# A change to a kernel

A Trainium2 kernel in Tile. Each change is traced through the code before it is run; then its result is given, and at the end why.

## The inputs

From the reference program:

~~~python
D_MODEL = 1024
BATCH = 1
SEQ = 256
DEPTH = 2
HEAD_DIM = 64
ROPE_DIM = HEAD_DIM // 4
ROPE_THETA = 500000.0
NORM_EPS = 1e-6
NEG_INF = -1e30
FORCE_SCORE = 1e6
MOBA_HEADS = D_MODEL // (2 * HEAD_DIM)
MOBA_BLOCK = 256
MOBA_TOPK = 3
MOBA_QCHUNK = 32
DIFF_HEADS = D_MODEL // (4 * HEAD_DIM)
DIFF_VDIM = 2 * HEAD_DIM
DIFF_QCHUNK = 128
MOBA_W = MOBA_HEADS * HEAD_DIM
DIFF_QK_W = DIFF_HEADS * 2 * HEAD_DIM
DIFF_V_W = DIFF_HEADS * DIFF_VDIM
EVEN_IN = 3 * MOBA_W + 2 * DIFF_QK_W + DIFF_V_W
EVEN_MIX = MOBA_W + DIFF_V_W
NSA_HEADS = D_MODEL // HEAD_DIM
NSA_GROUP = 4
NSA_KV_HEADS = NSA_HEADS // NSA_GROUP
CMP_BLOCK = 32
CMP_STRIDE = 16
CMP_HIDDEN = 256
SLC_BLOCK = 64
SLC_TOPN = 16
WINDOW = 512
NSA_QCHUNK = 16
NSA_Q_W = NSA_HEADS * HEAD_DIM
NSA_KV_W = NSA_KV_HEADS * HEAD_DIM
ODD_IN = NSA_Q_W + 6 * NSA_KV_W + 3 * NSA_HEADS
ODD_MIX = NSA_Q_W
MOE_GROUPS = 4
MOE_PER_GROUP = 4
MOE_EXPERTS = MOE_GROUPS * MOE_PER_GROUP
MOE_TOPK = 2
MOE_FF = 256
DEPTH_2 = 1
def setup_inputs(seed=0):
    out = dict(first_inputs(seed))
    for name, value in second_inputs(seed + 1).items():
        if name != "x":
            out[name + "_2"] = value
    return out
def setup_inputs(seed=0):
    import zlib
    import numpy as np
    out = dict(_drawn_inputs(seed))
    spreads = {}
    factors = {'norm1_g': 8.0,
     'norm2_g': 3.541,
     'ev_lambda': 8.0,
     'ev_subln_g': 6.379,
     'od_cmp_pos': 5.244,
     'od_cmp_b1': 8.0,
     'od_cmp_b2': 27.39,
     'moe_bg': 6.619,
     'moe_be': 8.0,
     'b_mod_2': 3.979,
     'conv_b_2': 5.006,
     'd_skip_2': 5.72,
     'ssd_norm_w_2': 6.205,
     'forget_b_2': 25.776,
     'b_router_group_2': 18.442,
     'b_router_expert_2': 56.318,
     'ln2_b_2': 2.822}
    for name, (base, spread) in spreads.items():
        noise = np.random.default_rng([zlib.crc32(name.encode()), seed]).standard_normal(out[name].shape)
        drawn = base * np.exp(spread * noise) if base else spread * noise
        out[name] = jnp.asarray(drawn.astype(out[name].dtype))
    for name, factor in factors.items():
        out[name] = (out[name] * factor).astype(out[name].dtype)
    return out
~~~

## The kernel

This version passes the check below. Parts that the changes do not touch are left out, as marked.

~~~python
import math
from contextlib import ExitStack, contextmanager
import concourse.bass as bass
import concourse.tile as tile
from concourse import mybir
from concourse.masks import make_identity
from concourse._compat import with_exitstack
F32 = mybir.dt.float32
F32R = mybir.dt.float32r
BF16 = mybir.dt.bfloat16
I32 = mybir.dt.int32
AF = mybir.ActivationFunctionType
OP = mybir.AluOpType
AX = mybir.AxisListType
ET = mybir.EngineType
P = 128
D = 1024
NT = 2
KB = D // P
HD = 64
NE = 16
CAP = 64
NEG = -1e30
NORM_EPS = 1e-6
LN_EPS = 1e-5
ALPHA = 2.0 ** 0.25
LAMBDA_INIT = 0.8 - 0.6
MORE_MAX = NT * P * 2 // (CAP + 1)
EXTRA_AT = 8
MIX_CAP = (10, 22, 34)
MOE_AT = (14, 27, 36)
LATER_AT = 12
GN = 4
NRING = 9
NLATE = 4
LATE_END = 4
GELU_C = math.sqrt(2.0 / math.pi)
@with_exitstack
def transformer_kernel(ctx: ExitStack, tc: tile.TileContext, A, out, stages=None):
    nc = tc.nc
    PE, ACT, DVE, POOL = nc.tensor, nc.scalar, nc.vector, nc.gpsimd
    def on(s):
        return stages is None or s in stages
    cp = ctx.enter_context(tc.tile_pool(name="cp", bufs=1))
    ring = ctx.enter_context(tc.tile_pool(name="ring", bufs=NRING))
    keep = ctx.enter_context(tc.tile_pool(name="keep", bufs=1))
    ps = ctx.enter_context(tc.tile_pool(name="ps", bufs=1, space=bass.MemoryType.PSUM))
    class Phase:
        pool = None
        def tile(self, *a, **k):
            return self.pool.tile(*a, **k)
    wk = Phase()
    @contextmanager
    def phase(name):
        with tc.tile_pool(name=name, bufs=1) as p:
            wk.pool = p
            yield
            wk.pool = None
    def f32(ap):
        return ap.bitcast(F32)
    def mm(o, l, r, start, stop):
        return PE.matmul(o, l, r, start=start, stop=stop, skip_group_check=True)
    def psA(name="pa"):
        return ps.tile([P, 512], F32, tag="pa", name=name, bufs=4)
    def psB(name="pb"):
        return ps.tile([P, 512], F32, tag="pb", name=name, bufs=4)
    def big(shape, dt=F32, name="big"):
        return keep.tile(shape, dt, tag="b8", name=name, bufs=5)
    def mid(shape, dt=F32, name="mid"):
        return wk.tile(shape, dt, tag="b4", name=name, bufs=NMID[0])
    def sml(shape, dt=F32, name="sml"):
        return keep.tile(shape, dt, tag="s", name=name, bufs=6)
    def row(name="row"):
        return keep.tile([P, 512], F32, tag="row", name=name, bufs=3)
    def tiny(shape, dt=F32, name="tiny"):
        return keep.tile(shape, dt, tag="tiny", name=name, bufs=20)
    NMID, NPR = [4], [3]
    late = [0]
    def rtile(name):
        if late[0]:
            late[0] += 1
            if (late[0] - 2) % (NRING + NLATE) >= NRING:
                return wk.tile([P, 2048], F32, tag="w2", name=name, bufs=NLATE)
        return ring.tile([P, 2048], F32, tag="w", name=name)
    def wtile(src, a, b, name="w"):
        step = 2048 // b
        out = []
        for a0 in range(0, a, step):
            n = min(step, a - a0)
            v = rtile(name)[:, :n * b].rearrange("p (a b) -> p a b", b=b)
            nc.sync.dma_start(v, src[:, a0:a0 + n])
            out += [v[:, j] for j in range(n)]
        return out
    ident = cp.tile([P, P], F32, name="ident")
    make_identity(nc, ident)
    identb = cp.tile([P, P], BF16, name="identb")
# ... lines 97 to 99 left out
    maskq = cp.tile([P, P], BF16, name="maskq")
    DVE.tensor_scalar(maskq, diff, 0.0, NEG, op0=OP.is_gt, op1=OP.mult)
    maskt = cp.tile([P, P], BF16, name="maskt")
    DVE.tensor_scalar(maskt, diff, 0.0, NEG, op0=OP.is_lt, op1=OP.mult)
    uinc = cp.tile([P, P], F32, name="uinc")
    DVE.tensor_scalar(uinc, diff, 0.0, None, op0=OP.is_ge)
    ustr = cp.tile([P, P], BF16, name="ustr")
    DVE.tensor_scalar(ustr, diff, 0.0, None, op0=OP.is_gt)
    ones = cp.tile([P, P], F32, name="ones")
    DVE.memset(ones, 1.0)
    mhalf = cp.tile([P, 1], F32, name="mhalf")
    DVE.memset(mhalf, -0.5)
    onesb = cp.tile([P, P], BF16, name="onesb")
    DVE.memset(onesb, 1.0)
    iota_c = cp.tile([P, CAP], F32, name="iota_c")
    POOL.iota(iota_c, pattern=[[1, CAP]], base=0, channel_multiplier=0, allow_small_or_imprecise_dtypes=True)
    iota_e = cp.tile([P, NE], F32, name="iota_e")
    POOL.iota(iota_e, pattern=[[1, NE]], base=0, channel_multiplier=0, allow_small_or_imprecise_dtypes=True)
    more = NT * P // CAP - 1
    iota_x = cp.tile([P, NE, more], F32, name="iota_x")
    POOL.iota(iota_x, pattern=[[-more, NE], [-1, more]], base=NE * more, channel_multiplier=0,
              allow_small_or_imprecise_dtypes=True)
    thr = cp.tile([P, NE, more], F32, name="thr")
    POOL.iota(thr, pattern=[[0, NE], [CAP, more]], base=CAP, channel_multiplier=0,
              allow_small_or_imprecise_dtypes=True)
    rank4 = cp.tile([P, 4], F32, name="rank4")
    POOL.iota(rank4, pattern=[[-1, 4]], base=4, channel_multiplier=0, allow_small_or_imprecise_dtypes=True)
    x = cp.tile([P, NT, D], F32, name="x")
    cT = {}
    def load_c(key, q):
        r = tiny([P, KB], name="craw" + key)
        q.dma_start(r, A[key].rearrange("o (p kb) -> p (o kb)", kb=KB))
        th = tiny([P, KB], name="cth" + key)
        ACT.activation(th, r, AF.Tanh, scale=0.5)
        DVE.scalar_tensor_tensor(th, th, 1.0, r, op0=OP.add, op1=OP.mult)
        t = cp.tile([P, KB, 32], F32, name="ct" + key)
        POOL.memset(t, 0.0)
        DVE.tensor_scalar(t[:, :, 0], th, 0.5, None, op0=OP.mult)
        cT[key] = t
    load_c("c", nc.sync)
    bcol = cp.tile([P, 3, 6, KB], F32, name="bcol")
    gcol = cp.tile([P, 2, 2, KB], F32, name="gcol")
    brow = cp.tile([48, P], F32, name="brow")
    DVE.memset(brow, 0.0)
    def load_bias(l, q):
        b = A["ada_b"][l] if l < 2 else A["b_mod_2"][0]
        q.dma_start(bcol[:, l], b.rearrange("(v p kb) -> p v kb", v=6, kb=KB))
        for a in range(2):
            q.dma_start(brow[16 * l + 8 * a:16 * l + 8 * a + 8],
                        b[(3 * a + 2) * D:(3 * a + 3) * D].rearrange("(j d) -> j d", d=P))
# ... lines 150 to 154 left out
    rope = cp.tile([P, NT, 2, 16], F32, name="rope")
    nc.scalar.dma_start(rope, A["rope"].rearrange("(t p) a b -> p t a b", p=P))
    prm = cp.tile([P, P], F32, name="prm")
    convw = cp.tile([P, 80], F32, name="convw")
    subln = cp.tile([P, 1], F32, name="subln")
    wr = cp.tile([P, 3, KB, 20], F32, name="wr")
    br = cp.tile([P, 3, 20], F32, name="br")
    def load_router(l):
        for c0, c1, w, b in ((0, 4, "moe_wg", "moe_bg"), (4, 20, "moe_we", "moe_be")) if l < 2 else \
                ((0, 4, "w_router_group_2", "b_router_group_2"), (4, 20, "w_router_expert_2", "b_router_expert_2")):
            i = l if l < 2 else 0
            nc.sync.dma_start(wr[:, l, :, c0:c1], A[w][i].rearrange("(p kb) n -> p kb n", kb=KB))
            nc.sync.dma_start(br[:, l, c0:c1], A[b][i].partition_broadcast(P))
    def load_mix0():
        nc.sync.dma_start(subln, A["ev_subln_g"].rearrange("o p -> p o"))
        load_router(0)
        load_bias(1, nc.sync)
    def load_rest():
        load_c("c_2", nc.sync)
        load_bias(2, nc.sync)
        load_router(1)
        load_router(2)
        prm_r = sml([P, P], name="prm_r")
        POOL.memset(prm_r, 0.0)
        nc.sync.dma_start(prm_r[0:64], A["conv_w_2"][0].rearrange("j (cb p) -> (j cb) p", p=P))
        nc.sync.dma_start(prm_r[64:80], A["conv_b_2"][0].rearrange("(cb p) -> cb p", p=P))
        nc.sync.dma_start(prm_r[80:88], A["ssd_norm_w_2"][0].rearrange("(cb p) -> cb p", p=P))
        nc.sync.dma_start(prm_r[88:120], A["od_cmp_pos"][0].rearrange("k (j h) d -> (k j) (h d)", h=2))
        nc.sync.dma_start(prm_r[121:122, 0:64], A["od_cmp_b2"][0, 0:1])
        nc.sync.dma_start(prm_r[121:122, 64:128], A["od_cmp_b2"][0, 0:1])
        pp = psB("pprm")
        PE.transpose(pp[:, :P], prm_r, ident)
        DVE.tensor_copy(prm, pp[:, :P])
        DVE.tensor_scalar(convw, prm[:, 0:80], 0.5, None, op0=OP.mult)
    tasks = []
    def ada_w(l):
        return A["ada_w"][l] if l < 2 else A["w_mod_2"][0]
    def gemv(l, v, hf):
        c0 = v * D + hf * 512
        wt = wtile(ada_w(l)[:, c0:c0 + 512].rearrange("(p kb) n -> p kb n", kb=KB), KB, 512, name="wada")
        acc = row("acc")
        c = cT["c" if l < 2 else "c_2"]
        if on_pe[0]:
            p = psB("pgemv")
            for k in range(2):
                for j in range(4):
                    mm(p[32 * j:32 * j + 32], c[:, 2 * j + k], wt[2 * j + k], k == 0, k == 1)
            ACT.activation(acc, p, AF.Copy)
        else:
            DVE.tensor_scalar(acc, wt[0], c[:, 0, 0:1], None, op0=OP.mult)
            for kb in range(1, KB):
                DVE.scalar_tensor_tensor(acc, wt[kb], c[:, kb, 0:1], acc, op0=OP.mult, op1=OP.add)
        return acc
    def mod_cols(l, v, name, finish):
        t = cp.tile([P, KB], F32, name="mc" + name)
        def half(hf):
            acc = gemv(l, v, hf).rearrange("q (p kb) -> q kb p", kb=KB)
            p = psB("pmod")
            s = slice(64 * hf, 64 * hf + 64)
            for kb in range(KB):
                mm(p[s, kb:kb + 1], acc[:, kb], ones[:, 0:1], True, True)
            finish(t[s], p[s, :KB], s)
        for hf in range(2):
            tasks.append(lambda hf=hf: half(hf))
        return t
    def mod_shift(l, v, name):
        return mod_cols(l, v, name, lambda o, p, s: DVE.tensor_add(o, p, bcol[s, l, v]))
    def mod_scale(l, v, i, name):
        def finish(o, p, s):
            DVE.scalar_tensor_tensor(o, p, 1.0, bcol[s, l, v], op0=OP.add, op1=OP.add)
            if l < 2:
                DVE.tensor_mul(o, o, gcol[s, i, l])
        return mod_cols(l, v, name, finish)
    def mod_gate(l, v, name, plus):
        out_ = {}
        def half(hf):
            if hf == 0:
                out_["g"] = keep.tile([P, D], F32, tag="gate", name="gate" + name, bufs=2)
            acc = gemv(l, v, hf)
            p = psB("pgate")
            s = slice(hf * 512, (hf + 1) * 512)
            r = 16 * l + 8 * ((v - 2) // 3) + 4 * hf
            mm(p, ones, acc, True, False)
            for j in range(4):
                mm(p[:, j * P:(j + 1) * P], ident[0:48, r + j:r + j + 1].to_broadcast([48, P]), brow, False, j == 3)
            ACT.activation(out_["g"][:, s], p, AF.Copy, bias=plus)
        for hf in range(2):
            tasks.append(lambda hf=hf: half(hf))
        return lambda: out_["g"]
    done = [0]
    cap = [36]
    on_pe = [True]
    def fill(n=1, pe=False):
        on_pe[0] = pe
        while n > 0 and tasks and done[0] < cap[0]:
            tasks.pop(0)()
            done[0] += 1
            n -= 1
    def fill_to(n):
        cap[0] = max(cap[0], n)
        fill(n - done[0], True)
    def pow_rstd(o, i, scale, eps):
        DVE.tensor_scalar(o, i, scale, eps, op0=OP.mult, op1=OP.add)
        POOL.tensor_tensor(o, o, mhalf[:, 0:1].to_broadcast(o.shape) if len(o.shape) == 2 else mhalf[:, 0:1, None].to_broadcast(o.shape),
                           op=OP.pow)
    def rms_stats(src):
        ss = tiny([P, NT, 2], name="ss")
        for hf in range(2):
            for t in range(NT):
                ACT.activation(row("junk"), src[:, t, hf * 512:(hf + 1) * 512], AF.Square,
                               accum_out=ss[:, t, hf:hf + 1])
        r = tiny([P, NT], name="rstd")
        DVE.tensor_add(r, ss[:, :, 0], ss[:, :, 1])
        pow_rstd(r, r, 1.0 / D, NORM_EPS)
        return r, None
    def ln_stats(src):
        mv = tiny([P, NT, 2], name="mv")
        st = [tiny([P, 2, 6], name="bn") for t in range(NT)]
        for hf in range(2):
            for t in range(NT):
                DVE.bn_stats(st[t][:, hf], src[:, t, hf * 512:(hf + 1) * 512])
        for t in range(NT):
            DVE.bn_aggr(mv[:, t], st[t])
        r = tiny([P, NT], name="rstd")
        pow_rstd(r, mv[:, :, 1], 1.0, LN_EPS)
        nb = tiny([P, NT], name="nb")
        DVE.scalar_tensor_tensor(nb, mv[:, :, 0], -1.0, r, op0=OP.mult, op1=OP.mult)
        return r, nb
    def stats(src, kind):
        return (rms_stats if kind == "rms" else ln_stats)(src)
    def normed(src, st):
        r, nb = st
        xn = big([P, NT, KB, P], name="xn")
        for t in range(NT):
# ... lines 289 to 299 left out
    def split_to(hi, lo, src, eng=None):
        ACT.activation(hi, src, AF.Copy)
        DVE.tensor_sub(lo, src, f32(hi))
    def transposed(xn, k2, ps_):
        p = ps_("ptr")
        for j in range(2):
            for t in range(NT):
                PE.transpose(p[:, j * 256 + t * P: j * 256 + (t + 1) * P], xn[:, t, 2 * k2 + j], ident)
        return p
# ... lines 309 to 327 left out
    def split_w(wv, n, name="ws"):
        hi = keep.tile([P, 512], F32R, tag="whi", name=name + "h", bufs=3)[:, :n]
        lo = keep.tile([P, 512], F32R, tag="wlo", name=name + "l", bufs=3)[:, :n]
        ACT.activation(hi, wv, AF.Copy)
        DVE.tensor_sub(lo, wv, f32(hi))
        return hi, lo
    def projA(h, src, n, kbs, k0=0):
        hi, lo = h
        wt = wtile(src[:, k0:], kbs - k0, n)
        if k0:
            wt = wtile(src[:, :k0], k0, n) + wt
        pt = [psA(f"pA{t}") for t in range(NT)]
        order = [(k0 + i) % kbs for i in range(kbs)]
        for kb in order:
            wh, wl = split_w(wt[kb], n)
            for t in range(NT):
                ts_ = slice(t * P, (t + 1) * P)
# ... lines 345 to 348 left out
    def projB(h, src, n, small=False):
        hi, lo = h
        if small:
            wv = wk.tile([P, KB, 48], F32, tag="wsm", name="wsm", bufs=1)[:, :, :n]
            for c0, s in src:
                nc.sync.dma_start(wv[:, :, c0:c0 + s.shape[2]], s)
            wt = [wv[:, kb] for kb in range(KB)]
        else:
            wt = wtile(src, KB, n)
        nb = (n + P - 1) // P
        pt = [psA(f"pB{m}")[:, :256] for m in range(nb)]
        for kb in range(KB):
            wh, wl = split_w(wt[kb], n)
            for m in range(nb):
                c = slice(m * P, min(n, (m + 1) * P))
# ... lines 364 to 367 left out
        return [pt[m][0:min(P, n - m * P)] for m in range(nb)]
    def w_cols(w, c0, n):
        return w[:, c0:c0 + n].rearrange("(p kb) n -> p kb n", kb=KB)
    def w_nat(w, c0, n):
        return w[:, c0:c0 + n].rearrange("(kb p) n -> p kb n", p=P)
    def out_proj(oT, w, kbs, evac, k0=0):
        for hf in range(2):
            pt = projA(oT, w_nat(w, hf * 512, 512), 512, kbs, k0)
            for t in range(NT):
                evac(t, hf, pt[t])
    def resid(gate_, alpha):
        def f(t, hf, p):
            gate = gate_()
            s = slice(hf * 512, (hf + 1) * 512)
            tmp = row("rtmp")
            DVE.tensor_mul(tmp, p, gate[:, s])
            if alpha == 1.0:
                (POOL if t == 0 else DVE).tensor_add(x[:, t, s], x[:, t, s], tmp)
            else:
                DVE.scalar_tensor_tensor(x[:, t, s], x[:, t, s], alpha, tmp, op0=OP.mult, op1=OP.add)
        def all_(t, hf, p):
            if t is not None:
                return f(t, hf, p)
            for hf in range(2):
                for t in range(NT):
                    f(t, hf, p[t][hf])
        return all_
    def apply_rope(v, t, nh):
        T = v[:, :nh, 0:16]
        a = wk.tile([P, 16, 16], F32, tag="ropa", name="ropa", bufs=1)[:, :nh]
        b = wk.tile([P, 16, 16], F32, tag="ropb", name="ropb", bufs=1)[:, :nh]
        cos = rope[:, t, 0][:, None, :].to_broadcast([P, nh, 16])
        nsin = rope[:, t, 1, 0:8][:, None, :].to_broadcast([P, nh, 8])
        psin = rope[:, t, 1, 8:16][:, None, :].to_broadcast([P, nh, 8])
        POOL.tensor_mul(a, T, cos)
        POOL.tensor_mul(b[:, :, 0:8], T[:, :, 8:16], nsin)
        POOL.tensor_mul(b[:, :, 8:16], T[:, :, 0:8], psin)
        POOL.tensor_add(T, a, b)
    def evac_qk(pt, dst, nh, scale, rope_n):
        for t in range(NT):
            ACT.activation(dst[:, t], pt[t][:, :nh * HD].rearrange("p (h d) -> p h d", d=HD), AF.Copy, scale=scale)
            if rope_n:
                apply_rope(dst[:, t], t, rope_n)
    def evac_v(pt, dst, n):
        for t in range(NT):
            DVE.tensor_copy(dst[:, t], pt[t][:, :n])
# ... lines 414 to 428 left out
    def softmax_pair(qa, ka, normalise=True):
        pr = wk.tile([P, 2, 384], F32, tag="pr", name="pr", bufs=NPR[0])
# ... lines 431 to 446 left out
    def scale_p(pr, h, s0, s1):
        DVE.tensor_scalar(pr[:, h, 0:P], pr[:, h, 0:P], s0, None, op0=OP.mult)
        DVE.tensor_scalar(pr[:, h, P:384], pr[:, h, P:384], s1, None, op0=OP.mult)
    evn = [0]
    def prob_T(prh):
        p = psB("ppt")
        for j in range(3):
            PE.transpose(p[:, j * P:(j + 1) * P], prh[:, j * P:(j + 1) * P], ident)
        d = wk.tile([P, 384], F32, tag="prT", name="prT", bufs=4)
        evn[0] += 1
        if evn[0] % 2:
            ACT.activation(d, p[:, :384], AF.Copy)
        else:
            DVE.tensor_copy(d, p[:, :384])
        return d
    def pv(o, v, prT, start=True, stop=True):
        mm(o[:, 0:256], v(0), prT[:, 0:256], start, False)
        mm(o[:, P:256], v(1), prT[:, 256:384], False, stop)
    def pipelined(n, start, finish, ahead):
        got = {}
        for i in range(n + ahead):
            if i < n:
                got[i] = start(i)
            if i >= ahead:
                finish(i - ahead, got.pop(i - ahead))
    def attn_heads(npair, qa, ka, v, oh, ol, i0, after=None, ahead=1):
        def start(i):
            return softmax_pair([qa(2 * i), qa(2 * i + 1)], [ka(2 * i), ka(2 * i + 1)])
        def finish(i, got):
            pr, ri = got
            if after:
                after(i)
            po = psB("po")
            for h in range(2):
                scale_p(pr, h, ri[:, 0, h:h + 1], ri[:, 1, h:h + 1])
                prT = prob_T(pr[:, h])
                pv(po[h * HD:(h + 1) * HD], lambda t, hh=2 * i + h: v(t, hh), prT)
            split_to(oh[:, i0 + i], ol[:, i0 + i], po[:, :256])
        pipelined(npair, start, finish, ahead)
    def moe(l, kind, sc, sh, W, ff, gate, alpha, need, later=None):
        fb = ff // P
        wsc = wk.tile([P, KB, 20], F32, tag="wsc", name="wsc", bufs=1)
        DVE.tensor_mul(wsc, wr[:, l], sc[:, :, None].to_broadcast([P, KB, 20]))
        p = psB("pcst")
        for kb in range(KB):
            mm(p[:, 0:20], sh[:, kb:kb + 1].to_broadcast([P, P]), wr[:, l, kb], kb == 0, kb == KB - 1)
        if kind == "ln":
            for kb in range(KB):
                mm(p[:, 32:52], ones, wsc[:, kb], kb == 0, kb == KB - 1)
        cst = wk.tile([P, 2, 20], F32, tag="cst", name="cst", bufs=1)
        DVE.tensor_add(cst[:, 0], p[:, 0:20], br[:, l])
        if kind == "ln":
            DVE.tensor_copy(cst[:, 1], p[:, 32:52])
        st = stats(x, kind)
        xT = big([P, KB, NT * P], name="xT")
        xv = x.rearrange("q t (p kb) -> q t kb p", kb=KB)
        for k2 in range(KB // 2):
            p = transposed(xv, k2, psA)
            if k2 % 2 == 0:
                ACT.activation(xT[:, 2 * k2:2 * k2 + 2], p.rearrange("p (a b) -> p a b", b=256), AF.Copy)
            else:
                DVE.tensor_copy(xT[:, 2 * k2:2 * k2 + 2], p.rearrange("p (a b) -> p a b", b=256))
        pl = psB("pl")
        for kb in range(KB):
            for t in range(NT):
                mm(pl[:, t * 32:t * 32 + 20], xT[:, kb, t * P:(t + 1) * P], wsc[:, kb], kb == 0 and t == 0,
                   kb == KB - 1)
        xn = normed(x, st)
        xh = big([P, NT, KB, P], F32R, name="xnh")
        xl = big([P, NT, KB, P], F32R, name="xnl")
        for t in range(NT):
            ACT.activation(xh[:, t], xn[:, t], AF.Copy)
            (DVE if t == 0 else POOL).tensor_sub(xl[:, t], xn[:, t], f32(xh[:, t]))
        fill_to(MOE_AT[l])
        lg = tiny([P, NT, 20], name="lg")
        r, nb = st
        for t in range(NT):
            DVE.scalar_tensor_tensor(lg[:, t], pl[:, t * 32:t * 32 + 20], r[:, t:t + 1], cst[:, 0],
                                     op0=OP.mult, op1=OP.add)
            if nb is not None:
                DVE.scalar_tensor_tensor(lg[:, t], cst[:, 1], nb[:, t:t + 1], lg[:, t], op0=OP.mult, op1=OP.add)
        def first_of(v, m, oh):
            c = tiny([P, NT, 4], name="fo")
            DVE.tensor_tensor(c, v, m[:, :, None].to_broadcast([P, NT, 4]), op=OP.is_ge)
            DVE.tensor_mul(c, c, rank4[:, None, :].to_broadcast([P, NT, 4]))
            cm = tiny([P, NT], name="fom")
            DVE.tensor_reduce(cm, c, axis=AX.X, op=OP.max)
            DVE.tensor_tensor(oh, c, cm[:, :, None].to_broadcast([P, NT, 4]), op=OP.is_equal)
        gl = lg[:, :, 0:4]
        gm = tiny([P, NT], name="gm")
        DVE.tensor_reduce(gm, gl, axis=AX.X, op=OP.max)
        goh = tiny([P, NT, 4], name="goh")
        first_of(gl, gm, goh)
        prod = tiny([P, NT, 4, 4], name="prod")
        DVE.tensor_mul(prod, lg[:, :, 4:20].rearrange("p t (g j) -> p t g j", j=4),
                       goh[:, :, :, None].to_broadcast([P, NT, 4, 4]))
        elg = tiny([P, NT, 4], name="elg")
        DVE.tensor_reduce(elg, prod.rearrange("p t g j -> p t j g"), axis=AX.X, op=OP.add)
        m1 = tiny([P, NT], name="m1")
        DVE.tensor_reduce(m1, elg, axis=AX.X, op=OP.max)
        oh1 = tiny([P, NT, 4], name="oh1")
        first_of(elg, m1, oh1)
        el2 = tiny([P, NT, 4], name="el2")
        DVE.scalar_tensor_tensor(el2, oh1, NEG, elg, op0=OP.mult, op1=OP.add)
        m2 = tiny([P, NT], name="m2")
        DVE.tensor_reduce(m2, el2, axis=AX.X, op=OP.max)
# ... lines 553 to 569 left out
        G = big([P, NT, NE * CAP], F32R, name="G")
        def slots(e0, n):
            for t in range(NT):
                DVE.tensor_tensor(G[:, t, e0 * CAP:(e0 + n) * CAP].rearrange("p (e c) -> p e c", c=CAP),
                                  iota_c[:, None, :].to_broadcast([P, n, CAP]),
                                  posm[:, t, e0:e0 + n, None].to_broadcast([P, n, CAP]), op=OP.is_equal)
        slots(0, GN)
        over = wk.tile([P, NE, more], F32, tag="over", name="over", bufs=1)
# ... lines 578 to 620 left out
        def slot_w(g, e, o, p):
            for t in range(NT):
                mm(p[0:CAP, o:o + 1], f32(g(t)), combf[:, t, e:e + 1], t == 0, t == NT - 1)
        def weights(e):
            def of(n, k):
                v = W[n][e]
                if len(v.shape) == 3:
                    v = v.rearrange("o a b -> (o a) b")
                return v.rearrange("(p k) n -> p k n", k=k)
            return [(of(n, k), k, c) for n, k, c in (("gate", KB, ff), ("up", KB, ff), ("down", fb, D))]
        def loaded(e):
            return [wtile(*a, "we") for a in weights(e)]
        def loaded_late(e):
            def one(src, k, c):
                n, have = 1024 // c, {}
                def get(i):
                    if i // n not in have:
                        v = wk.tile([P, 2048], F32, tag="w2", name="wx", bufs=NLATE)[:, :n * c]
                        v = v.rearrange("p (a b) -> p a b", b=c)
                        nc.scalar.dma_start(v, src[:, i // n * n:i // n * n + n])
                        have[i // n] = v
                    return have[i // n][:, i % n]
                return get
            return [one(*a) for a in weights(e)]
        def up_part(w, xg):
            ph = psB("ph")
            for kb in range(KB):
                mm(ph[0:64, :ff], xg(kb), w[0](kb), kb == 0, kb == KB - 1)
                mm(ph[64:128, :ff], xg(kb), w[1](kb), kb == 0, kb == KB - 1)
            return ph
        def act_part(ph, csi):
            gp, up = ph[0:64, :ff], ph[64:128, :ff]
            th = row("th")[0:CAP, :ff]
            ACT.activation(th, gp, AF.Tanh, scale=0.5)
            DVE.scalar_tensor_tensor(th, th, 1.0, gp, op0=OP.add, op1=OP.mult)
            a = wk.tile([CAP, 512], F32, tag="act", name="act", bufs=1)[:, :ff]
            DVE.scalar_tensor_tensor(a, th, csi, up, op0=OP.mult, op1=OP.mult)
            return a
        def slots_T(g):
            p = psB("pS")
            for t in range(NT):
                PE.transpose(p[0:CAP, t * P:(t + 1) * P], f32(g(t)), ident)
            S = wk.tile([P, NT * P], F32R, tag="S", name="S", bufs=3)
            ACT.activation(S[0:CAP], p[0:CAP, :256], AF.Copy)
            DVE.tensor_copy(S[CAP:P], f32(S[0:CAP]))
            return S
        def act_T(a):
            pT = psB("paT")
            av = a.rearrange("q (p f) -> q f p", f=fb)
            for f in range(fb):
                PE.transpose(pT[:, f * CAP:(f + 1) * CAP], av[:, f], ident[:CAP, :CAP])
            aT = wk.tile([P, 4 * CAP], F32, tag="aT", name="aT", bufs=2)[:, :fb * CAP]
            ACT.activation(aT, pT[:, :fb * CAP], AF.Copy)
            return aT
        def down_part(w, aT):
            py = psB("py")
            for f in range(fb):
                for hf in range(2):
                    mm(py[64 * hf:64 * hf + 64], aT[:, f * CAP:(f + 1) * CAP], w[2](f)[:, hf * 512:(hf + 1) * 512],
                       f == 0, f == fb - 1)
            y = [keep.tile([P, 512], F32R, tag=("whi", "wlo")[hf], name=f"y{hf}", bufs=3) for hf in range(2)]
            for hf in range(2):
                s, o = slice(64 * hf, 64 * hf + 64), slice(64 - 64 * hf, 128 - 64 * hf)
                ACT.activation(y[hf][s], py[s], AF.Copy)
                DVE.tensor_sub(y[hf][o], py[s], f32(y[hf][s]))
            return y
        def scatter(S, y, first, last):
            for t in range(NT):
                for hf in range(2):
                    mm(yacc[t][hf], S[:, t * P:(t + 1) * P], y[hf], first, last)
        def extra():
            top = tiny([P, 1], name="xtop")
            DVE.tensor_reduce(top, over.rearrange("p e b -> p (e b)"), axis=AX.X, op=OP.max)
            this = wk.tile([P, NE, more], F32, tag="xthis", name="xthis", bufs=1)
# ... lines 695 to 698 left out
            def pick(o, v):
                tmp = tiny([P, NE], name="xpick")
                DVE.tensor_mul(tmp, v, eoh)
                DVE.tensor_reduce(o, tmp, axis=AX.X, op=OP.add)
# ... lines 703 to 712 left out
            Gb = wk.tile([P, NT, CAP], F32R, tag="Gb", name="Gb", bufs=1)
# ... lines 714 to 732 left out
            cb = tiny([CAP, 1], name="csb")
            DVE.tensor_scalar(cb, p[0:CAP, 0:1], 0.5, None, op0=OP.mult)
            S = slots_T(lambda t: Gb[:, t])
            a = act_part(up_part(w, lambda kb: xb[:, kb]), cb)
            scatter(S, down_part(w, act_T(a)), False, False)
        cs = tiny([CAP, NE], name="cs")
        def slot_ws(e0, n):
            p = psB("pcs")
            for e in range(e0, e0 + n):
                slot_w(lambda t: G[:, t, e * CAP:(e + 1) * CAP], e, e, p)
            DVE.tensor_scalar(cs[:, e0:e0 + n], p[0:CAP, e0:e0 + n], 0.5, None, op0=OP.mult)
        xg = {0: big([P, KB, GN * CAP], name="xg")}
        for k2 in range(KB // 2):
            gather(xg[0], 0, k2)
        yacc = [[psA(f"yacc{t}{hf}") for hf in range(2)] for t in range(NT)]
        late[0] = 1
        st_ = {}
        for e in range(NE + 2):
            if e < NE:
                w = [w_.__getitem__ for w_ in loaded(e)]
                g, i = divmod(e, GN)
                ph = up_part(w, lambda kb: xg[g][:, kb, i * CAP:(i + 1) * CAP])
                if i == 0:
                    slot_ws(g * GN, GN)
                a = act_part(ph, cs[:, e:e + 1])
            if 0 <= e - 1 < NE:
                pw, aT, S = st_[e - 1]
                st_[e - 1] = S, down_part(pw, aT)
            if e < NE:
                S = slots_T(lambda t: G[:, t, e * CAP:(e + 1) * CAP])
                if e == 0:
                    slots(GN, NE - GN)
                if g + 1 < NE // GN:
                    if i == 0:
                        xg[g + 1] = big([P, KB, GN * CAP], name="xg")
                    gather(xg[g + 1], (g + 1) * GN, i)
            if e >= 2:
                S_, y = st_.pop(e - 2)
                scatter(S_, y, e == 2, e == NE + 1)
            if e < NE:
                st_[e] = w, act_T(a), S
            if e == LATE_END:
                late[0] = 0
            if e == LATER_AT and later:
                later()
            if e == EXTRA_AT:
                n = nc.values_load(nover_i[0:1, 0:1], engines=(ET.PE, ET.Activation, ET.DVE, ET.SP))
                for i in range(MORE_MAX):
                    with tc.If(n > i):
                        extra()
        fill_to(need)
        resid(gate, alpha)(None, None, yacc)
    def first_moe(l):
        moe(l, "rms", m[l]["sc2"], m[l]["sh2"],
            dict(gate=A["moe_w_gate"][l], up=A["moe_w_up"][l], down=A["moe_w_down"][l]), 256, m[l]["g2"], 1.0,
            12 * l + 12, load_rest if l == 0 else None)
    def even_mixer(h, gate):
        w = A["ev_w_in"][0]
        lp = sml([P, 4, 64], name="lp")
        nc.sync.dma_start(lp, A["ev_lambda"].partition_broadcast(P).rearrange("p o a b -> p (o a) b"))
        lpr = sml([P, 2, 64], name="lpr")
        lpv = lp.rearrange("p (a b) d -> p a b d", b=2)
        DVE.tensor_mul(lpr, lpv[:, :, 0], lpv[:, :, 1])
        le = tiny([P, 2], name="le")
        DVE.tensor_reduce(le, lpr, axis=AX.X, op=OP.add)
# ... lines 798 to 801 left out
        def proj(c):
            return projA(h, w_cols(w, c * 512, 512), 512, KB)
        def hd(T):
            return lambda n: T[64 * (n % 2):64 * (n % 2) + 64, n // 2]
        oh = big([P, KB, NT * P], F32R, name="oTh")
        ol = big([P, KB, NT * P], F32R, name="oTl")
# ... lines 808 to 810 left out
        kb = mid([P, NT, 8, HD], name="kb")
# ... lines 812 to 838 left out
        def d_start(i):
            return softmax_pair([q2(2 * i), q2(2 * i + 1)], [k2(2 * i), k2(2 * i + 1)])
# ... lines 841 to 875 left out
        va = late["va"]
        attn_heads(4, hd(late["qT"]), hd(late["kT"]), lambda t, n: va[:, t, n * HD:(n + 1) * HD], oh, ol, 0,
                   lambda i: norm_ob() if i == 0 else fill())
        fill_to(6)
        out_proj((oh, ol), A["ev_w_out"][0], KB, resid(gate, 1.0), 4)
    def odd_mixer(h, gate):
        w = A["od_w_in"][0]
        pg = projB(h, [(0, w_cols(w, 2560, 48))], 48, small=True)[0]
        gT = wk.tile([48, 256], F32, tag="gT", name="gT", bufs=1)
        ACT.activation(gT, pg, AF.Tanh, scale=0.5)
        gt = wk.tile([P, NT, 48], F32, tag="gtk", name="gtk", bufs=1)
# ... lines 887 to 891 left out
        def proj(c):
            return projA(h, w_cols(w, c * 512, 512), 512, KB)
        def dup_T(src, nh, evac):
            for i in range(0, nh, 2):
                p = psB("pdup")
                for j in range(2):
                    for t in range(NT):
                        PE.transpose(p[0:HD, j * 256 + t * P:j * 256 + (t + 1) * P], src[:, t, i + j], ident)
                evac(i, p[0:HD].rearrange("p (a b) -> p a b", b=256))
# ... lines 901 to 904 left out
        def evac_c(i, p):
            ACT.activation(kc2[0:64, i:i + 2, 0:256], p, AF.Copy)
            DVE.tensor_copy(kc2[64:128, i:i + 2, 0:255], kc2[0:64, i:i + 2, 1:256])
        dup_T(kcv, 8, evac_c)
        blk = big([P, 2, 16, 64], name="blk")
        for s in range(2):
            for g in range(4):
                src = kc2[:, 4 * s + g, 0:1]
                v = bass.AP(tensor=src.tensor, offset=src.offset, ap=[src.ap[0], [2, 16], [16, 15]])
                DVE.tensor_tensor(blk[:, s, :, g * 15:(g + 1) * 15], v,
                                  prm[:, 88 + 16 * s:104 + 16 * s, None].to_broadcast([P, 16, 15]), op=OP.add)
        w1 = [wtile(A["od_cmp_w1"][0, s].rearrange("(j p) f -> p j f", p=P), 16, 256, name="cw1")
              for s in range(2)]
        pc = psB("pcmp")
# ... lines 919 to 940 left out
        w2 = wk.tile([P, 2, 2, HD], F32, tag="cw2", name="cw2", bufs=1)
        nc.sync.dma_start(w2, A["od_cmp_w2"][0].rearrange("s (f p) e -> p s f e", p=P))
        w2d = wk.tile([P, 2, 2, HD], F32, tag="cw2d", name="cw2d", bufs=1)
# ... lines 944 to 947 left out
        kcT = wk.tile([P, 60], F32, tag="kcT", name="kcT", bufs=1)
        DVE.tensor_scalar(kcT, p[:, 0:60], prm[:, 121:122], None, op0=OP.add)
        b2v = wk.tile([16, HD], F32, tag="b2v", name="b2v", bufs=1)
        nc.sync.dma_start(b2v, A["od_cmp_b2"][0, 1].partition_broadcast(16))
        vc = wk.tile([P, 4, HD], F32, tag="vc", name="vc", bufs=1)
# ... lines 953 to 959 left out
        b2b = wk.tile([P, HD], F32, tag="b2b", name="b2b", bufs=1)
# ... lines 961 to 976 left out
            def evac_k(i, p, s=s):
                ACT.activation(kwT[0:64, i:i + 2, s], p, AF.Copy)
                DVE.tensor_copy(kwT[64:128, i:i + 2, s], kwT[0:64, i:i + 2, s])
            dup_T(kv, 4, evac_k)
            POOL.tensor_copy(vw[:, s], kv[:, :, 4:8].rearrange("p t h d -> p t (h d)"))
        cmask = wk.tile([P, NT, 15], F32, tag="cmask", name="cmask", bufs=1)
        POOL.iota(cmask, pattern=[[P, NT], [-16, 15]], base=-31, channel_multiplier=1,
                  allow_small_or_imprecise_dtypes=True)
        cval = wk.tile([P, NT], F32, tag="cval", name="cval", bufs=1)
# ... lines 986 to 988 left out
        for t in range(NT):
# ... lines 990 to 996 left out
            e = wk.tile([P, 16, 32], F32, tag="ec", name="ec", bufs=1)
# ... lines 998 to 1017 left out
        def o_start(n):
# ... lines 1019 to 1031 left out
            pr = wk.tile([P, 2, 384], F32, tag="pr", name="pr", bufs=NPR[0])
# ... lines 1033 to 1042 left out
        def o_finish(n, got):
# ... lines 1044 to 1049 left out
            for s in range(2):
                scale_p(pr, s, ri[:, 0, s:s + 1], ri[:, 1, s:s + 1])
                prT = prob_T(pr[:, s])
                pv(o, lambda t: vw[:, s, t, g * HD:(g + 1) * HD], prT, False, s == 1)
            if n % 2:
                split_to(oh[:, i], ol[:, i], po[i][:, :256])
                fill()
        pipelined(16, o_start, o_finish, 1)
        fill_to(18)
        out_proj((oh, ol), A["od_w_out"][0], KB, resid(gate, 1.0))
    OFF = [0]
    for s in (1024, 2048, 16, 512, 512, 512, 8, 1024, 1024):
        OFF.append(OFF[-1] + s)
    def hybrid_mixer(h, emit):
        w = A["w_in_2"][0]
        pd = projB(h, [(0, w_cols(w, OFF[2], 16)), (16, w_cols(w, OFF[6], 8))], 24, small=True)[0]
        bcol = wk.tile([24, 2], F32, tag="bcol", name="bcol", bufs=1)
# ... lines 1067 to 1071 left out
        def t24(nm):
            return sml([24, 256], name=nm)
# ... lines 1074 to 1087 left out
        dtn = wk.tile([P, NT, 24], F32, tag="dtn", name="dtn", bufs=1)
        DVE.tensor_copy(dtn, p[:, :48].rearrange("p (t n) -> p t n", t=NT))
        alog = wk.tile([P, 16], F32, tag="alog", name="alog", bufs=1)
        nc.sync.dma_start(alog, A["a_log_2"][0].partition_broadcast(P))
        ACT.activation(alog, alog, AF.Exp)
        a = wk.tile([P, NT, 16], F32, tag="adt", name="adt", bufs=1)
# ... lines 1094 to 1102 left out
        cum = wk.tile([P, 64], F32, tag="cum", name="cum", bufs=1)
        DVE.tensor_copy(cum, p[:, 0:64])
        nF = cum[:, 0:16].rearrange("p (t h) -> p t h", t=NT)
        toend = wk.tile([P, 3, 16], F32, tag="toend", name="toend", bufs=1)
# ... lines 1107 to 1112 left out
        def conv_block(cb, pt, dst):
            ub = wk.tile([P, 260], F32, tag="ub", name="ub", bufs=1)
            POOL.memset(ub[:, 0:3], 0.0)
            ACT.activation(ub[:, 3:259], pt, AF.Copy)
            v = sml([P, 256], name="cv")
            DVE.tensor_scalar(v, ub[:, 0:256], convw[:, cb:cb + 1], convw[:, 64 + cb:65 + cb], op0=OP.mult, op1=OP.add)
            for j in range(1, 4):
                DVE.scalar_tensor_tensor(v, ub[:, j:j + 256], convw[:, 16 * j + cb:16 * j + cb + 1], v,
                                         op0=OP.mult, op1=OP.add)
            th = sml([P, 256], name="cth")
            ACT.activation(th, v, AF.Tanh)
            DVE.scalar_tensor_tensor(dst, th, 1.0, v, op0=OP.add, op1=OP.mult)
        def conv_chunk(c):
            pts = projB(h, w_cols(w, OFF[1] + c * 512, 512), 512)
            for m, pt in enumerate(pts):
                cb = 4 * c + m
                dst = xsT[:, cb] if c < 2 else (bT if c == 2 else cTt)[:, m]
                conv_block(cb, pt, dst)
            fill()
        qk = []
        for c in range(2):
# ... lines 1134 to 1145 left out
            T = big([66, 8, 256], name=f"augT{c}")
            for i in range(0, 8, 2):
# ... lines 1148 to 1153 left out
                else:
                    DVE.tensor_copy(T[:, i:i + 2], p[:66].rearrange("p (a b) -> p a b", b=256))
            qk.append(T)
        vf = mid([P, NT, 512], name="vf")
        evac_v(projA(h, w_cols(w, OFF[5], 512), 512, KB), vf, 512)
        oh = mid([P, 4, 256], F32R, name="ofh")
        ol = mid([P, 4, 256], F32R, name="ofl")
        attn_heads(4, lambda n: qk[0][:, n], lambda n: qk[1][:, n], lambda t, n: vf[:, t, n * HD:(n + 1) * HD],
                   oh, ol, 0, lambda i: conv_chunk((2, 3, 0, 1)[i]) if i < 3 else None)
        conv_chunk(1)
        cbm = big([P, 4, 384], name="cbm")
# ... lines 1165 to 1177 left out
        dsk_r = wk.tile([P, 16], F32, tag="dskr", name="dskr", bufs=1)
        nc.sync.dma_start(dsk_r, A["d_skip_2"][0].partition_broadcast(P))
        dsk = wk.tile([P, 8], F32, tag="dsk", name="dsk", bufs=1)
        for j in range(2):
            DVE.tensor_copy(dsk[64 * j:64 * j + 64], dsk_r[64 * j:64 * j + 64, j:16:2])
        nw = wk.tile([P, 8], F32, tag="nw", name="nw", bufs=1)
        DVE.tensor_copy(nw, prm[:, 80:88])
        for b in range(8):
            py = psA("py_ssd")
            for hh in range(2):
# ... lines 1188 to 1194 left out
                dm = wk.tile([P, 384], F32, tag="prT", name="dm", bufs=4)
# ... lines 1196 to 1205 left out
        g2s = wk.tile([P, 256], F32, tag="g2s", name="g2s", bufs=1)
# ... lines 1207 to 1232 left out
        def gated_proj(oT, wo, kbs, off, evac):
            for hf in range(2):
                s = slice(hf * 512, (hf + 1) * 512)
                gt = mid([P, NT, 512], name="sig")
                pt = projA(h, w_cols(w, off + hf * 512, 512), 512, KB)
                for t in range(NT):
                    ACT.activation(gt[:, t], pt[t], AF.Tanh, scale=0.5)
                    POOL.tensor_scalar(gt[:, t], gt[:, t], 1.0, None, op0=OP.add)
                pt = projA(oT, w_nat(wo, hf * 512, 512), 512, kbs)
                for t in range(NT):
                    evac(t, s, pt[t], gt[:, t])
        def ev_att(t, s, p, gt):
            DVE.scalar_tensor_tensor(mg[:, t, s], p, 0.5, gt, op0=OP.mult, op1=OP.mult)
        def ev_ssd(t, s, p, gt):
            tmp = row("stmp")
            DVE.scalar_tensor_tensor(tmp, p, rss[:, t:t + 1], gt, op0=OP.mult, op1=OP.mult)
            DVE.tensor_add(mg[:, t, s], mg[:, t, s], tmp)
# ... lines 1250 to 1253 left out
        for i in range(0, KB, 2):
# ... lines 1255 to 1259 left out
            split_to(mh[:, i:i + 2], ml[:, i:i + 2], p.rearrange("p (a b) -> p a b", b=256))
        fill_to(30)
        out_proj((mh, ml), A["w_o_2"][0], KB, emit)
    def rows(tiles, *vs):
        for t, v in zip(tiles, vs):
            nc.sync.dma_start(t, v.partition_broadcast(P))
        return tiles
# ... lines 1267 to 1280 left out
    def ada(l):
        plus = 0.0 if l < 2 else 1.0
        return dict(sh1=mod_shift(l, 0, f"sh1{l}"), sc1=mod_scale(l, 1, 0, f"sc1{l}"),
                    g1=mod_gate(l, 2, f"g1{l}", plus), sh2=mod_shift(l, 3, f"sh2{l}"),
                    sc2=mod_scale(l, 4, 1, f"sc2{l}"), g2=mod_gate(l, 5, f"g2{l}", plus))
    m = [ada(l) for l in range(3)]
    for l in range(2):
        if l == 0 and not on("mix0"):
            load_mix0()
        if l or not on("mix0"):
            fill_to(12 * l + 4)
        if on(f"mix{l}"):
            with phase(f"mix{l}"):
                NMID[0] = (6, 4)[l]
                h = to_T(normed(x, stats(x, "rms")), m[l]["sc1"], m[l]["sh1"], None if l else lambda: fill_to(4))
                cap[0] = MIX_CAP[l]
                (even_mixer if l == 0 else odd_mixer)(h, m[l]["g1"])
        fill_to(12 * l + 10)
        if on(f"moe{l}"):
            with phase(f"moe{l}"):
                first_moe(l)
        else:
            if l == 0:
                load_rest()
            fill_to(12 * l + 12)
    if on("fin"):
        fg = big([P, D], name="fg")
        nc.sync.dma_start(fg, A["final_g"].partition_broadcast(P))
        r, _ = rms_stats(x)
        for t in range(NT):
            DVE.scalar_tensor_tensor(x[:, t], x[:, t], r[:, t:t + 1], fg, op0=OP.mult, op1=OP.mult)
    fill_to(28)
    if on("mix2"):
        with phase("mix2"):
# ... lines 1315 to 1317 left out
            deep_norm(*rows([mid([P, D], name="lng"), mid([P, D], name="lnb")], A["ln1_g_2"][0], A["ln1_b_2"][0]))
    fill_to(34)
    if on("moe2"):
        ln = []
        with phase("moe2"):
            def later():
                t = big([P, 2, D], name="lnp")
                ln.extend(rows([t[:, 0], t[:, 1]], A["ln2_g_2"][0], A["ln2_b_2"][0]))
# ... lines 1326 to 1329 left out
    else:
        fill_to(36)
        for t in range(NT):
            nc.sync.dma_start(out[0, t * P:(t + 1) * P], x[:, t])
_INS = ['x', 'c', 'norm1_g', 'norm2_g', 'final_g', 'ada_w', 'ada_b', 'ev_w_in', 'ev_w_out', 'ev_lambda',
# ... lines 1335 to 1340 left out
def rope_table():
    import numpy as np
    pos = np.arange(256, dtype=np.float32)
    inv = (np.float32(500000.0) ** (-np.arange(0, 16, 2, dtype=np.float32) / np.float32(16))).astype(np.float32)
    ang = pos[:, None] * inv[None, :]
    c, s = np.cos(ang), np.sin(ang)
    t = np.stack([np.concatenate([c, c], 1), np.concatenate([-s, s], 1)], 1)
    return np.ascontiguousarray(t.astype(np.float32))
def build(inputs, stages=None):
    import numpy as np
    import concourse.bacc as bacc
    nc = bacc.Bacc("TRN2", target_bir_lowering=False, num_devices=1)
    arrays, A = {}, {}
    for name in _INS + ["rope"]:
        a = rope_table() if name == "rope" else np.ascontiguousarray(inputs[name])
        arrays[f"in_{name}_dram"] = a
        A[name] = nc.dram_tensor(f"in_{name}_dram", a.shape, mybir.dt.from_np(a.dtype), kind="ExternalInput").ap()
    out = nc.dram_tensor("out_0_dram", (1, 256, 1024), F32, kind="ExternalOutput").ap()
    with tile.TileContext(nc) as tc:
        transformer_kernel(tc, A, out, stages)
    return nc, arrays
def kernel(**inputs):
    from concourse.bass_utils import run_bass_kernel_spmd
    nc, arrays = build(inputs)
    r = run_bass_kernel_spmd(nc, [arrays], core_ids=[0])
    return r.results[0]["out_0_dram"]
~~~

## The check

Each version is built for the chip and then run in the instruction-level simulator with its race detector on. The run must end, and the outputs must be finite and agree with the reference within bounds. A version can fail by a data race, a semaphore race, a deadlock, NaN or inf, wrong values, a read of memory that it has not written, or a refusal by the build. The simulator fills memory that was never written with NaN and refuses most reads of bytes that still belong to an earlier tile. Tile gives a tile its slot at its first write; tiles of one tag take their slots in the order in which the code first writes them, while other ready work may be reordered; a deadlock over slots is found when the kernel is built.

## Change 1, to the kernel above

~~~diff
--- before.py
+++ after.py
@@ -28,7 +28,7 @@
 MORE_MAX = NT * P * 2 // (CAP + 1)
 EXTRA_AT = 8
 MIX_CAP = (10, 22, 34)
-MOE_AT = (14, 27, 36)
+MOE_AT = (13, 25, 36)
 LATER_AT = 12
 GN = 4
 NRING = 9
@@ -189,9 +189,10 @@
     tasks = []
     def ada_w(l):
         return A["ada_w"][l] if l < 2 else A["w_mod_2"][0]
-    def gemv(l, v, hf):
+    def ada_load(l, v, hf):
         c0 = v * D + hf * 512
-        wt = wtile(ada_w(l)[:, c0:c0 + 512].rearrange("(p kb) n -> p kb n", kb=KB), KB, 512, name="wada")
+        return wtile(ada_w(l)[:, c0:c0 + 512].rearrange("(p kb) n -> p kb n", kb=KB), KB, 512, name="wada")
+    def gemv(l, wt):
         acc = row("acc")
         c = cT["c" if l < 2 else "c_2"]
         if on_pe[0]:
@@ -207,15 +208,15 @@
         return acc
     def mod_cols(l, v, name, finish):
         t = cp.tile([P, KB], F32, name="mc" + name)
-        def half(hf):
-            acc = gemv(l, v, hf).rearrange("q (p kb) -> q kb p", kb=KB)
+        def half(hf, wt):
+            acc = gemv(l, wt).rearrange("q (p kb) -> q kb p", kb=KB)
             p = psB("pmod")
             s = slice(64 * hf, 64 * hf + 64)
             for kb in range(KB):
                 mm(p[s, kb:kb + 1], acc[:, kb], ones[:, 0:1], True, True)
             finish(t[s], p[s, :KB], s)
         for hf in range(2):
-            tasks.append(lambda hf=hf: half(hf))
+            tasks.append((lambda hf=hf: ada_load(l, v, hf), lambda wt, hf=hf: half(hf, wt)))
         return t
     def mod_shift(l, v, name):
         return mod_cols(l, v, name, lambda o, p, s: DVE.tensor_add(o, p, bcol[s, l, v]))
@@ -227,10 +228,10 @@
         return mod_cols(l, v, name, finish)
     def mod_gate(l, v, name, plus):
         out_ = {}
-        def half(hf):
+        def half(hf, wt):
             if hf == 0:
                 out_["g"] = keep.tile([P, D], F32, tag="gate", name="gate" + name, bufs=2)
-            acc = gemv(l, v, hf)
+            acc = gemv(l, wt)
             p = psB("pgate")
             s = slice(hf * 512, (hf + 1) * 512)
             r = 16 * l + 8 * ((v - 2) // 3) + 4 * hf
@@ -239,7 +240,7 @@
                 mm(p[:, j * P:(j + 1) * P], ident[0:48, r + j:r + j + 1].to_broadcast([48, P]), brow, False, j == 3)
             ACT.activation(out_["g"][:, s], p, AF.Copy, bias=plus)
         for hf in range(2):
-            tasks.append(lambda hf=hf: half(hf))
+            tasks.append((lambda hf=hf: ada_load(l, v, hf), lambda wt, hf=hf: half(hf, wt)))
         return lambda: out_["g"]
     done = [0]
     cap = [36]
@@ -247,12 +248,24 @@
     def fill(n=1, pe=False):
         on_pe[0] = pe
         while n > 0 and tasks and done[0] < cap[0]:
-            tasks.pop(0)()
+            load, compute = tasks.pop(0)
+            compute(load())
             done[0] += 1
             n -= 1
     def fill_to(n):
         cap[0] = max(cap[0], n)
         fill(n - done[0], True)
+    def fill_later(n):
+        todo = []
+        while done[0] < n and tasks:
+            load, compute = tasks.pop(0)
+            todo.append((compute, load()))
+            done[0] += 1
+        def rest():
+            on_pe[0] = True
+            for compute, wt in todo:
+                compute(wt)
+        return rest
     def pow_rstd(o, i, scale, eps):
         DVE.tensor_scalar(o, i, scale, eps, op0=OP.mult, op1=OP.add)
         POOL.tensor_tensor(o, o, mhalf[:, 0:1].to_broadcast(o.shape) if len(o.shape) == 2 else mhalf[:, 0:1, None].to_broadcast(o.shape),
@@ -517,7 +530,7 @@
         for t in range(NT):
             ACT.activation(xh[:, t], xn[:, t], AF.Copy)
             (DVE if t == 0 else POOL).tensor_sub(xl[:, t], xn[:, t], f32(xh[:, t]))
-        fill_to(MOE_AT[l])
+        ada_rest = fill_later(MOE_AT[l])
         lg = tiny([P, NT, 20], name="lg")
         r, nb = st
         for t in range(NT):
@@ -762,6 +775,7 @@
                 S = slots_T(lambda t: G[:, t, e * CAP:(e + 1) * CAP])
                 if e == 0:
                     slots(GN, NE - GN)
+                    ada_rest()
                 if g + 1 < NE // GN:
                     if i == 0:
                         xg[g + 1] = big([P, KB, GN * CAP], name="xg")
~~~

### Trace

1. The diff, in order.
 - `MOE_AT` goes from (14, 27, 36) to (13, 25, 36): how many modulation tasks the MoE takes early.
 - `ada_load` is split from `gemv`. It takes ring tag "w" tiles through `wtile` and the sync DMA queue. `gemv(l, wt)` keeps tags "row" and "pb".
 - `mod_cols` and `mod_gate`: `half` gains `wt`, and tasks become (load, compute) pairs. Tags "pb" and "gate" and the `cp` columns are touched.
 - `fill` unpacks the pair. New `fill_later` loads now and returns a closure that computes.
 - `moe`: `fill_to(MOE_AT[l])` becomes `ada_rest = fill_later(MOE_AT[l])`, and `ada_rest()` runs in trip e == 0 after `slots(GN, NE - GN)`.

2. Names and closures. `lambda hf=hf: ada_load(l, v, hf)` takes l and v from the arguments of one `mod_cols` or `mod_gate` call, and binds hf as a default. `half(hf, wt)` uses l, v, name and finish from the same scope, and `gemv(l, wt)` no longer reads v or hf. In `rest`, `for compute, wt in todo` walks stored pairs, so late binding of the while loop's `compute` does not matter. Each stored wt is the list of eight views from `wtile`. The plain path is `compute(load())`, the old order except that the gate tile object is now created after the load; it is still first written by the ACT copy. Names and values agree.

3. Task counts. `ada(l)` queues twelve tasks: sh1 0-1, sc1 2-3, g1 4-5, sh2 6-7, sc2 8-9, g2 10-11. Before moe 0, `fill_to(12 * l + 10)` gives done = 10, and `cap` in mix 0 is also 10. `fill_later(13)` takes 10, 11 and 12: both g2 halves and the first half of layer 1's sh1. Before moe 1, done = 22 (cap 22, then `fill_to(22)`), and `fill_later(25)` takes 22, 23 and 24. Before moe 2, `fill_to(34)` gives 34, and 34 and 35 are taken.
 Could a later stage start short? After moe 0 done = 13; mix 1 begins with `fill_to(16)`. After moe 1 done = 25; `fill_to(28)` follows. Both reach the same counts as before. `fill_later` does not raise `cap`, but mix 1 and mix 2 set or raise it themselves before their `fill()` calls: `cap[0] = MIX_CAP[l]` in the first, `fill_to(28)` ahead of the second, whose own setting is on left-out lines. In the second, `fill_to(30)` and `fill_to(34)` still force the rest.

4. Who reads the gate and when? `resid(gate, alpha)` calls `gate_()` only inside `f`, reached from the last line of `moe`, after the loop. `ada_rest()` ran in trip 0, so `out_["g"]` exists and both halves are written. sc2 and sh2 of the layer are tasks 6 to 9, computed before `moe` was entered. Layer 1's sh1 half is read in mix 1, much later. This closes on the call in the last line.

5. Inputs of the deferred computes. Task 12 adds `bcol[s, 1, 0]`, loaded by `load_bias(1, nc.sync)` in `load_mix0`. Task 24 uses `cT["c_2"]` and `bcol[:, 2]`, both from `load_rest`, passed as `later` in moe 0 and run at e == 12. Tasks 34 and 35 use `brow` rows 40-47, from `load_bias(2)`. All writes precede the reads in trace order, so Tile orders them.

6. Ring slots, moe 0 and 1. Does holding loaded weights block the ring? An ada load is KB = 8 by 512, step 4: two tiles. Three tasks hold 6. Expert 0, with ff = 256, needs one tile for gate (step 8), one for up and one for down (fb = 2, step 2): 3 tiles. `late[0] = 1` is set before the loop, so these have (late - 2) % 13 = 0, 1, 2, all below 9 and all in the ring. That makes 6 + 3 = 9 = `NRING`. `loaded(1)` is traced after `ada_rest()`, so its slots come from released tiles. Exactly full, with no wait on a compute still to be traced.

7. Ring slots, moe 2. The weights' shapes stand on left-out lines, but `row("th")[0:CAP, :ff]` and the 4 * CAP columns of aT bound ff by 512. At 512: gate 2 tiles, up 2, down 2, so 6, plus 4 from two tasks: 10, one over 9. Is that a cycle? In order of first write, slots go to four task tiles, four gate/up tiles and the first down tile. The tenth, the second down tile, waits for any release. `up_part(0)` reads only the four gate/up tiles, already placed, so its matmuls run and free them. The task tiles are freed by `gemv`, whose weights were also loaded earlier. The second down tile is first read by `down_part` at e = 1, issued on PE after `ada_rest`. The sync queue may stall behind that DMA, but nothing that `up_part(0)`, `slot_ws`, `slots_T` or the deferred gemvs need comes later on that queue. Whichever slot the tenth gets, its release depends only on earlier work. It resolves as a stall.

8. Ring rotation after that. `ada_rest` calls no `rtile`, so the late counter is as before: tiles 10-13 of each 13 go to "w2". `extra` at e == 8 takes "w2" tiles through `loaded_late`, after `late[0] = 0` at e == 4; the changed tasks add none there.

9. PSUM. The four "pa" banks belong to `yacc`, first written at e == 2. The deferred tasks use only `psB`. Traced around them in trip 0: ph (read by `act_part`), pcs (read into cs), pS (copied to S), then pgemv and pgate or pmod per task, each copied out by ACT or DVE before further rotation is required. Before the change pl was live over the fill; now it is already read into lg. No "pb" tile traced before `ada_rest` is read after it, so four slots suffice. Within pgemv, each of the four quadrants has its own start and stop pair. The Trainium skill says a first matmul clears the bits of its bank in the quadrants it writes, so the four accumulation groups stay apart. In pgate the start matmul covers all 512 columns and the four additions accumulate on it.

10. SBUF tags. "row" has 3 slots: th of `act_part` is fully read by the DVE op that makes a before `ada_rest`; each acc is consumed inside its own task. No row tile is held over trips. "gate" has 2: g1 of the layer is last read in the mixer, and the previous g2 in the previous MoE, so the slot for g2 is free. "tiny" and "b8" are not used by the tasks. No tile was added or grew, so the space is unchanged.

11. Engine neighbours. PE runs the deferred matmuls between the S transposes and the gathers for group 1; DVE does the mod adds after `slots(4, 12)`; ACT does the copies. `act_T(a)` at the end of trip 0 needs a, made earlier on DVE, and no deferred op waits on it. No wait was removed by hand; Tile derives them all. Operands are the old ones, with the ACT and DVE reading PSUM and Pool untouched.

12. Weighing. The riskiest new access is the tenth ring tile in moe 2, a DMA that waits while four slots hold ada weights. It closes on `up_part`, which reads only w[0] and w[1], and on `ada_rest()` standing before the first `down_part`. Values are computed by the same instructions from the same data. Unseen lines (`gather`, `extra`) cannot be checked for ring use. The forecast is a pass.

Verdict before the run: it passes the check (chance of passing: 88 in 100).

### Result

The version passed the check.

## Why change 1 passed

A near version deadlocked:

~~~text
DeadlockException: Deadlock detected!
Tile wada_6187 (needed by I-6188, InstDMACopy from kernel.py::91) is waiting for a slot of tag 'w' of pool 'ring' (bufs=9); all of that tag's slots are held by wada_6169, wada_6171, wada_6173, wada_6175, wada_6177, wada_6179, wada_6181, wada_6183, wada_6185.
If the tiles on a line above must be live at the same time, raise bufs= for their tag or give some of them another tag.
  line 1378, in kernel: nc, arrays = build(inputs)
  line 1373, in build: with tile.TileContext(nc) as tc:
~~~

From that version to this one:

~~~diff
--- before.py
+++ after.py
@@ -29,5 +29,5 @@
 EXTRA_AT = 8
 MIX_CAP = (10, 22, 34)
-MOE_AT = (14, 27, 36)
+MOE_AT = (13, 25, 36)
 LATER_AT = 12
 GN = 4
~~~

The ring has `NRING` = 9 slots for tag "w". Tile places tiles of one tag in the order of their first writes. `fill_later` loads all its tasks before anything computes on them, at two tiles each (8 by 512, four rows per tile). Expert 0's weights follow in the same ring.

With (13, 25, 36), moe 0 takes 13 - 10 = 3 tasks and moe 1 takes 25 - 22 = 3: six tiles, plus three for expert 0 at ff = 256, so exactly 9. `up_part` can run, and `ada_rest()` stands before `loaded(1)`.

The near version differs only in `MOE_AT = (14, 27, 36)`. In moe 1 that gives 27 - 22 = 5 tasks, ten tiles. The message agrees: nine `wada` tiles hold every slot and `wada_6187` waits. It does not name the MoE, but only five tasks make ten, and moe 0 takes 14 - 10 = 4 and moe 2 takes 36 - 34 = 2, so it is moe 1.

A deferred gemv cannot free a slot: its `pgemv` is a "pb" tile first written after `ph`, and `ph` needs expert 0's weights, queued in "w" behind the tenth tile.

The deciding rule is the slot rule stated with the check, confirmed by the message. The near version yields no program.

On a chip. No chip run of this version is shown, and a pass in the simulator leaves that open.

The trace in hindsight. The forecast was right. Step 6 decided it: 6 + 3 = 9 = `NRING`, with `ada_rest()` traced before `loaded(1)`. 

Step 7's tenth tile in moe 2 rests on left-out shapes; 36 - 34 = 2 tasks give four tiles, and the 512 is only a bound. The pass settles that the actual shapes do not deadlock, not that a tenth tile occurs. Step 12 named that doubtful tile as riskiest, though the exact fit of step 6 is the printed risk. Step 8's use of `loaded_late` in `extra`, and step 5's call of `load_mix0`, stand on left-out lines.

To carry over. When a change issues loads early and defers their computes, count every tile of that tag held until the deferred point, plus the tiles needed to reach it, for each layer, against `bufs`.
